# A change to a kernel

A Trainium2 kernel in raw Bass. Each change is traced through the code before it is run; then its result is given, and at the end why.

## The inputs

From the reference program:

~~~python
D_MODEL = 2048
BATCH = 1
SEQ = 2048
DEPTH = 1
CHUNK = 64
MEM_TOKENS = 256
MIX_WIDTH = D_MODEL
A_HEAD_DIM = 64
A_WIDTH = MIX_WIDTH // 2
A_HEADS = A_WIDTH // A_HEAD_DIM
A_KV_HEADS = max(1, A_HEADS // 8)
A_GROUP = A_HEADS // A_KV_HEADS
A_KV_WIDTH = A_KV_HEADS * A_HEAD_DIM
WINDOW = 128
WINDOW_CHUNKS = WINDOW // CHUNK
A_KEYS = WINDOW_CHUNKS * CHUNK
CONV_WIDTH = MIX_WIDTH // 4
CONV_TAPS = 3
MEM_HEADS = 4
MEM_WIDTH = MIX_WIDTH - A_WIDTH - CONV_WIDTH
MEM_HEAD_DIM = MEM_WIDTH // MEM_HEADS
N_BUCKETS = 32
MAX_DISTANCE = WINDOW
EPS = 1e-6
SPLIT_SIZES = (A_WIDTH, A_KV_WIDTH, A_KV_WIDTH, A_WIDTH,
               CONV_WIDTH, CONV_WIDTH, CONV_WIDTH, CONV_WIDTH,
               MEM_WIDTH, MEM_WIDTH)
IN_WIDTH = sum(SPLIT_SIZES)
kernel_name = "hymba_style_swa_sink_shortconv_memxattn_layer"
_drawn_inputs = setup_inputs
def setup_inputs(seed: int = 0) -> dict:
    key = jax.random.key(seed)
    ks = jax.random.split(key, 16)
    f32 = jnp.float32
    x = jax.random.normal(ks[0], (BATCH, SEQ, D_MODEL), f32)
    mem = jax.random.normal(ks[1], (BATCH, MEM_TOKENS, D_MODEL), f32)
    ln_gain = 1.0 + 0.02 * jax.random.normal(ks[2], (DEPTH, D_MODEL), f32)
    w_in = jax.random.normal(ks[3], (DEPTH, D_MODEL, IN_WIDTH), f32) * D_MODEL ** -0.5
    q_norm_a = 1.0 + 0.02 * jax.random.normal(ks[4], (DEPTH, A_HEAD_DIM), f32)
    k_norm_a = 1.0 + 0.02 * jax.random.normal(ks[5], (DEPTH, A_HEAD_DIM), f32)
    sinks = 0.5 * jax.random.normal(ks[6], (DEPTH, A_HEADS), f32)
    conv_w = jax.random.normal(ks[7], (DEPTH, CONV_TAPS, CONV_WIDTH), f32) * CONV_TAPS ** -0.5
    mem_ln_gain = 1.0 + 0.02 * jax.random.normal(ks[8], (DEPTH, D_MODEL), f32)
    w_mem_kv = jax.random.normal(ks[9], (DEPTH, D_MODEL, 2 * MEM_WIDTH), f32) * D_MODEL ** -0.5
    q_norm_m = 1.0 + 0.02 * jax.random.normal(ks[10], (DEPTH, MEM_HEAD_DIM), f32)
    k_norm_m = 1.0 + 0.02 * jax.random.normal(ks[11], (DEPTH, MEM_HEAD_DIM), f32)
    w_out = jax.random.normal(ks[12], (DEPTH, MIX_WIDTH, D_MODEL), f32) * MIX_WIDTH ** -0.5
    rel_bias = 0.5 * jax.random.normal(ks[13], (N_BUCKETS, A_HEADS), f32)
    return {"x": x, "mem": mem, "ln_gain": ln_gain, "w_in": w_in,
            "q_norm_a": q_norm_a, "k_norm_a": k_norm_a, "sinks": sinks, "conv_w": conv_w,
            "mem_ln_gain": mem_ln_gain, "w_mem_kv": w_mem_kv, "q_norm_m": q_norm_m,
            "k_norm_m": k_norm_m, "w_out": w_out, "rel_bias": rel_bias}
def setup_inputs(seed=0):
    import zlib
    import numpy as np
    out = dict(_drawn_inputs(seed))
    spreads = {}
    factors = {'ln_gain': 4.698,
     'q_norm_a': 57.51,
     'k_norm_a': 49.679,
     'sinks': 8.0,
     'mem_ln_gain': 41.3,
     'q_norm_m': 40.006,
     'k_norm_m': 40.375,
     'rel_bias': 8.0}
    for name, (base, spread) in spreads.items():
        noise = np.random.default_rng([zlib.crc32(name.encode()), seed]).standard_normal(out[name].shape)
        drawn = base * np.exp(spread * noise) if base else spread * noise
        out[name] = __import__('jax').numpy.asarray(drawn.astype(out[name].dtype))
    for name, factor in factors.items():
        out[name] = (out[name] * factor).astype(out[name].dtype)
    return out
~~~

## The kernel

This version passes the check below. Parts that the changes do not touch are left out, as marked.

~~~python
import math
from contextlib import ExitStack
import numpy as np
import concourse.bass as bass
from concourse import mybir
F32 = mybir.dt.float32
F32R = mybir.dt.float32r
ALU = mybir.AluOpType
ACT = mybir.ActivationFunctionType
AX = mybir.AxisListType
P = 128
D = 2048
SEQ = 2048
# ... lines 14 to 16 left out
KEYS = 2 * CHUNK
M_HEADS, M_HEAD = 4, 128
EPS = 1e-6
BUCKETS, MAX_DISTANCE = 32, 128
MASKED = -1e30
TOK = 512
GROUPS = SEQ // TOK
KT = D // P
TT = TOK // P
CHUNKS = TOK // CHUNK
SLOT = 1024
HALF = SLOT // 2
KV_SLOTS, SB_SLOTS = 4, 8
Q_A, KV_A, G_A, B_C, C_C, X_C, G_C, Q_M, G_M = 0, 1024, 1280, 2304, 2816, 3328, 3840, 4352, 4864
TOKEN_BLOCKS = ("KV", "QM", "QA0", "QA1")
BLOCKS = ["KV", "QM", "QA0", "QA1", "C", "X", "B", "GM", "GC"]
COLUMN = {"KV": KV_A, "QM": Q_M, "QA0": Q_A, "QA1": Q_A + 512, "C": C_C, "X": X_C, "B": B_C,
          "GM": G_M, "GC": G_C}
GATED = {"GM": (0, 3), "GC": (1, 2)}
LAST_GATES = 2
FLOW_SLOTS = KV_SLOTS + SB_SLOTS * (len(BLOCKS) - 1)
GATE_SLOT0 = FLOW_SLOTS
GROUP_SLOTS = GATE_SLOT0 + LAST_GATES * SB_SLOTS
MEM_SLOTS = 2 * SB_SLOTS
OUT_BASE = MEM_SLOTS + GROUPS * GROUP_SLOTS
USES = len(BLOCKS) + LAST_GATES
MEM_USES = 2
MEM_DONE = 2
# ... lines 45 to 66 stand in the diff
for _j, _b in enumerate(BLOCKS):
    _s += KV_SLOTS if _b == "KV" else SB_SLOTS
    LAST_SLOT[_s - 1] = (_j, _b)
FIRST_TURNS = [[]] * 5 + [[0], [1], [2], [3, 4], [5, 6], [7, 8], [9, 10], [11, 12], [13, 14], [15], []]
K_TURN_MEM = 12
BIAS_AT = 3
MEM_GAIN, GAIN, TAPS, NORMS, VECS = 0, KT, 2 * KT, 2 * KT + 12, 2 * KT + 16
REL = KEYS + CHUNK - 1
ROW = REL + 1
PRODUCTS = (("A11", "B11"), ("S2", "T2"), ("A12", "B21"), ("S3", "T3"), ("S1", "T1"), ("A22", "T4"),
            ("S4", "B22"))
T_ROW = {"T1": 0, "T3": 1, "T4": 2, "T2": 3}
OPENS = (0, 1, 4)
HALF_K = KT // 2
PRODUCT_SLOTS = 4
PAIR_SLOTS = len(PRODUCTS) * PRODUCT_SLOTS
PAIRS = 4
OUT_SLOTS = PAIRS * PAIR_SLOTS
# ... lines 85 to 104 stand in the diff
TAIL_LOADS = {81: 0, 82: 1, 83: 2}
def bucket_one_hot():
    rel = np.arange(REL) - (KEYS - 1)
    half, exact = BUCKETS // 2, BUCKETS // 4
    n = np.abs(rel)
    nf = np.maximum(n, 1).astype(np.float32)
    large = exact + (np.log(nf / np.float32(exact)) / np.float32(math.log(MAX_DISTANCE / exact))
                     * np.float32(half - exact)).astype(np.int32)
    bucket = np.where(rel > 0, half, 0) + np.where(n < exact, n, np.minimum(large, half - 1))
    return (np.arange(BUCKETS)[:, None] == bucket[None, :]).astype(np.float32)
def program(nc, x, mem, ln_gain, w_in, q_norm_a, k_norm_a, sinks, conv_w, mem_ln_gain, w_mem_kv,
            q_norm_m, k_norm_m, w_out, rel_bias, one_hot, bias_rows, mixed_rows, w_sums, out):
    x, mem, out = x[0], mem[0], out[0]
    w_in, w_mem_kv, w_out = w_in[0], w_mem_kv[0], w_out[0]
    ctx = ExitStack()
    with ctx:
        def sb(name, shape, dt=F32):
            return ctx.enter_context(nc.sbuf_tensor(name, shape, dt))
        def bank(name, shape):
            return ctx.enter_context(nc.psum_tensor(name, shape, F32))
        def sem(name):
            return ctx.enter_context(nc.semaphore(name))
        mix_at = -(-nc.sbuf_base // 32) * 32
        mix_hi = sb("mix_hi", [P, KT, TOK], F32R)
        mix_lo = sb("mix_lo", [P, KT, TOK], F32R)
        ungated = nc.alloc_sbuf_tensor_at("ungated", [P, KT, TOK], F32, offset=mix_at)
        early = nc.alloc_sbuf_tensor_at("early", [P, KT, TOK], F32, offset=mix_at + KT * TOK * 4)
        xt = sb("xt", [P, D])
# ... lines 133 to 143 left out
        stage = sb("stage", [P, TT, 512])
# ... lines 145 to 153 left out
        x_bufs = (xt, xt, x_far, xt)
        p1 = xt[:, :].rearrange("p (t c) -> p t c", t=TT)
        u2 = nc.alloc_sbuf_tensor_at("u2", [P, TT, 512], F32, offset=vals_at)
        u3 = nc.alloc_sbuf_tensor_at("u3", [P, TT, 512], F32, offset=u3_at)
# ... lines 158 to 187 left out
        neg_max = sb("neg_max", [P, 4])
        shift = sb("shift", [P, 4])
        sink_in = sb("sink_in", [P, 4])
        sink_exp = sb("sink_exp", [P, 4])
        total = sb("total", [P, 4])
        denom = sb("denom", [P, 4])
        inverse = sb("inverse", [P, 4])
        rel_tab = sb("rel_tab", [BUCKETS, 16])
        acc = [bank(f"acc{b}", [P, 512]) for b in range(4)]
        ps_s = bank("ps_s", [P, 512])
        ps_t = bank("ps_t", [P, 512])
        ps_o = bank("ps_o", [P, 512])
        ps_z = bank("ps_z", [P, 512])
        vecs_in = sem("vecs_in")
        vecs_turned = sem("vecs_turned")
        vecs_ready = sem("vecs_ready")
        c_dma = sem("c_dma")
        c_pool = sem("c_pool")
        c_dve = sem("c_dve")
        bias_mm = sem("bias_mm")
        bias_sb = sem("bias_sb")
        bias_out = sem("bias_out")
        bias_in = sem("bias_in")
        raw_in = [sem(f"raw_in{i}") for i in range(4)]
        hi_ready = sem("hi_ready")
        lo_ready = sem("lo_ready")
        half_used = sem("half_used")
        dense_done = sem("dense_done")
        bank_free = [sem(f"bank_free{b}") for b in range(4)]
        x_in = sem("x_in")
        first_in = [sem(f"first_in{i}") for i in range(2 + TT)]
        x_squares = sem("x_squares")
        x_meaned = sem("x_meaned")
        x_summed = sem("x_summed")
        x_scaled = sem("x_scaled")
        x_rstd = sem("x_rstd")
        x_turned = sem("x_turned")
        x_flipped = sem("x_flipped")
        x_hi = sem("x_hi")
        x_free = sem("x_free")
        carried = sem("carried")
        v_hi = sem("v_hi")
        v_ready = sem("v_ready")
        pt_high = sem("pt_high")
        o_low = sem("o_low")
        q_normed = sem("q_normed")
        q_turned = sem("q_turned")
        k_squared = sem("k_squared")
        k_summed = sem("k_summed")
        k_meaned = sem("k_meaned")
        k_rstd = sem("k_rstd")
        k_normed = sem("k_normed")
        k_turned = sem("k_turned")
        k_ready = sem("k_ready")
        mem_ready = sem("mem_ready")
        unmasked = sem("unmasked")
        q_squared = sem("q_squared")
        q_summed = sem("q_summed")
        q_meaned = sem("q_meaned")
        q_rstd = sem("q_rstd")
# ... lines 248 to 282 left out
        OUT_DONE = GROUPS * 3 * USES + MEM_DONE
# ... lines 284 to 289 left out
        def product_banks(r, i):
            one, other = (ps_s, ps_t, ps_o, ps_z), acc
            first = (one, other) if r % 2 == 0 else (other, one)
            return first[i % 2]
# ... lines 294 to 304 left out
        def out_block(r, token_half, column_half):
            row, col = (r // 2) * 1024 + 512 * token_half, (r % 2) * 1024 + 512 * column_half
            return slice(row, row + 512), slice(col, col + 512)
# ... lines 308 to 321 left out
        def q_blocks(kind):
            return slice(12, 16) if kind == 0 else slice(4 * kind - 4, 4 * kind)
        def next_rows(k):
            return early[:, :, :].rearrange("p (t a) c -> p t (a c)", t=TT)[:, :, P * k:P * k + P]
# ... lines 326 to 335 left out
        def _(sp):
            def weights(slot_mod, count, first, src):
                if not first:
# ... lines 339 to 341 left out
            def move_probs(g, u):
                sp.wait_ge(turned, g * UNITS + u + 3)
# ... lines 344 to 346 left out
            def vec(row, n, src):
                sp.dma_start(vec_rows[row:row + n, :], src).then_inc(vecs_in, 16)
# ... lines 349 to 358 left out
            for tile in range(TT):
# ... lines 360 to 382 left out
            for g in range(GROUPS):
# ... lines 384 to 405 left out
            sp.wait_ge(t_stored, 16 * 4 * GROUPS)
            for j in range(OUT_SLOTS):
# ... lines 408 to 411 left out
                else:
                    row = 1024 * (name[1] == "2") + 256 * s
                    col = 1024 * (r % 2) + 512 * (name[2] == "2")
                    src = w_out[row:row + 256, col:col + 512]
                weights(j % 4, OUT_BASE + j, False, src)
        @block.gpsimd
        def _(pool):
# ... lines 419 to 427 left out
                    at = 2 * (slot_mod % 2) + half
                    pool.wait_ge(hi_ready, 2 * count + half + 1)
                    nc.gpsimd.tensor_tensor(w_lo[:, at, :],
                                            raw[:, slot_mod, HALF * half:HALF * half + HALF],
                                            w_hi[:, at, :].bitcast(F32),
                                            ALU.subtract).then_inc(lo_ready, 1)
            def rsqrt(dst, src, n, mean, mean_count, done):
                pool.wait_ge(mean, mean_count)
                nc.gpsimd.tensor_tensor(dst, src, minus_half[:, 0:n], ALU.pow).then_inc(done, 1)
            def query_squares(g, kind, part):
                for b in (2 * part, 2 * part + 1):
                    pool.wait_ge(bank_free[b], g * USES + MEM_USES + kind + 2)
                b = 4 * (kind - 1) + 2 * part
                q = ungated[:, b:b + 2, :]
                nc.gpsimd.tensor_tensor(early[:, b:b + 2, :], q, q, ALU.mult).then_inc(q_squared, 1)
            def x_item(tile):
                rsqrt(x_scale[:, :], x_mean[:, 1:2], 1, x_meaned, tile + 1, x_rstd)
            x_item(0)
            x_item(1)
            low(0, 0)
            low(1, 1)
            for s in range(MEM_SLOTS):
                low((s + 2) % 4, s + 2)
                if s < TT:
                    x_item(2 + s)
                if s == SB_SLOTS:
                    rsqrt(k_scale[:, :], k_mean[:, :], 8, k_meaned, 1, k_rstd)
# ... lines 455 to 460 stand in the diff
                    if s in SQUARE_AT:
                        query_squares(g, *SQUARE_AT[s])
                    if s in RSQRT_AT:
                        kind, part = RSQRT_AT[s]
# ... lines 465 to 472 stand in the diff
                nc.gpsimd.tensor_tensor(to[:, t, :], to[:, t, :], stage[:, t, :],
                                        ALU.add).then_inc(resid_added, 1)
            for j in range(OUT_SLOTS):
                if j + 2 < OUT_SLOTS:
                    low((j + 2) % 4, OUT_BASE + j + 2)
                r, at = j // PAIR_SLOTS, j % PAIR_SLOTS
                if at in (9, 10):
                    for t in (2 * (at - 9), 2 * (at - 9) + 1):
                        add_resid(r, u2, t, t + 1, 16)
                if at in (18, 19):
                    for t in (2 * (at - 18), 2 * (at - 18) + 1):
                        add_resid(r, u3, t, 8 + t + 1, 48)
                if at in (21, 22):
                    for t in (2 * (at - 21), 2 * (at - 21) + 1):
                        add_resid(r, p1, t, 12, 64)
        @block.scalar
        def _(act):
            for tile in range(2):
                act.dma_start(first_rows(tile), mem[P * tile:P * tile + P, :].rearrange(
                    "p (k c) -> p k c", c=P)).then_inc(first_in[tile], 16)
            for s in (exped, probs_t_ready, o_ready):
                act.sem_inc(s, 1)
            for b in (2, 3):
                act.sem_inc(bank_free[b], MEM_USES)
            def high(slot_mod, count, early_slot=False):
                act.wait_ge(raw_in[slot_mod], (count - slot_mod) * 4 + 16)
                for half in range(2):
                    if not early_slot:
                        act.wait_ge(half_used, 2 * (count - 2) + half + 1)
                    nc.scalar.activation(w_hi[:, 2 * (slot_mod % 2) + half, :],
                                         raw[:, slot_mod, HALF * half:HALF * half + HALF],
                                         ACT.Copy).then_inc(hi_ready, 1)
            def x_load(g, n):
                if n == 2:
                    act.wait_ge(valued, (g + 1) * UNITS + 1)
                else:
                    act.wait_ge(x_flipped, g * TT + min(n, 2) + 1)
                row = (g + 1) * TOK + X_TILES[n] * P
                act.dma_start(x_bufs[n][:, :], x[row:row + P, :]).then_inc(x_in, 16)
            def first_square(tile, rows):
                if tile:
                    act.wait_ge(x_summed, tile)
                for q in range(4):
                    if tile or q:
                        act.wait_ge(x_squares, tile * 4 + q)
                    nc.scalar.activation(ps_z[:, :].rearrange("p (k c) -> p k c", c=P),
                                         rows[:, 4 * q:4 * q + 4, :], ACT.Square,
                                         accum_out=x_sq[:, q:q + 1]).then_inc(x_squares, 1)
            def x_square(g, n):
                tile = X_TILES[n]
                act.wait_ge(x_in, (g * TT + n) * 16 + 16)
                act.wait_ge(x_meaned, 2 + TT + g * TT + n)
                if tile == 2:
                    act.wait_ge(conv_step, (g + 1) * CONV_STEPS)
                else:
                    act.wait_ge(scored, g * UNITS + {3: 8, 0: 16, 1: 24}[tile])
                nc.scalar.activation(early[:, 4 * tile:4 * tile + 4, :].rearrange("p b t -> p (b t)"),
                                     x_bufs[n][:, :], ACT.Square,
                                     accum_out=x_sq[:, 0:1]).then_inc(x_squares, 1)
            def first_high(k):
                act.wait_ge(x_turned, 8 + k + 1)
                nc.scalar.activation(h_hi[:, k, :], turn_banks[k % 2][:, :], ACT.Copy,
                                     scale=gain[:, k:k + 1]).then_inc(x_hi, 1)
            def mem_high(quad):
                tile, q = quad % 2, quad // 2
                act.wait_ge(x_turned, quad + 1)
                for j in range(4):
                    k = 4 * q + j
                    hi = nc.scalar.activation(mix_hi[:, k, P * tile:P * tile + P],
                                              mem_banks[quad % 4][:, j * P:j * P + P],
                                              ACT.Copy, scale=mem_gain[:, k:k + 1])
                hi.then_inc(x_hi, 1)
            def h_high(g, k):
                act.wait_ge(x_flipped, g * TT + TT + 1)
                act.wait_ge(half_used, 2 * (MEM_SLOTS + (g + 1) * GROUP_SLOTS - SB_SLOTS) + k + 1)
                nc.scalar.activation(h_hi[:, k, :].rearrange("p (t c) -> p t c", c=P),
                                     next_rows(k), ACT.Copy,
                                     scale=gain[:, k:k + 1]).then_inc(x_hi, 1)
            def mix_store(g, m):
                quarter = (3, 2, 0, 1)[m]
                act.wait_ge(mixed, g * 16 + m * 4 + 5)
                act.dma_start(mixed_rows[4 * quarter:4 * quarter + 4, :, TOK * g:TOK * g + TOK]
                              .rearrange("b p t -> p b t"),
                              ungated[:, 4 * quarter:4 * quarter + 4, :]).then_inc(mix_stored, 16)
            def mix_load(c, blocks, landed):
                act.wait_ge(mix_stored, 16 * 4 * (GROUPS - 1))
# ... lines 559 to 577 left out
            def values_kv(g, slots):
                act.wait_ge(valued, g * UNITS + 1)
                act.wait_ge(x_flipped, g * TT + 1)
# ... lines 581 to 584 left out
                for t in range(TT):
# ... lines 586 to 617 left out
            def softmax_exp(g, u):
                U = g * UNITS + u
# ... lines 620 to 635 left out
            def probs_high(g, u):
                U = g * UNITS + u
# ... lines 638 to 641 left out
            def attention_out(g, u):
                U = g * UNITS + u
# ... lines 644 to 671 left out
            for s in range(MEM_SLOTS):
# ... lines 673 to 683 left out
                if s < TT:
# ... lines 685 to 692 left out
            def a_high(j, h):
# ... lines 694 to 705 left out
                else:
                    act.wait_ge(valued, GROUPS * UNITS + 1)
                nc.scalar.activation(a_hi[:, 2 * (j % 2) + h, :], a_source(j, h),
                                     ACT.Copy).then_inc(a_hi_ready, 1)
            for g in range(GROUPS):
                base = g * GROUP_SLOTS + MEM_SLOTS
                last = g == GROUPS - 1
                for s in range(GROUP_SLOTS):
# ... lines 714 to 724 left out
                    if s in VALUES_AT:
                        attention_out(g, VALUES_AT[s])
                    if s in SPLIT_AT:
                        probs_high(g, SPLIT_AT[s])
                    if s in SCORES_AT:
                        softmax_exp(g, SCORES_AT[s])
                    if s in T_STORE_AT:
                        t_store(g, T_STORE_AT[s])
                    if s in T_LOAD_AT:
                        t_load(g, T_LOAD_AT[s])
                    if s == MIX_STORE_NEXT and g:
                        mix_store(g - 1, 3)
                    if not last:
                        if s in MIX_STORE_AT:
                            mix_store(g, MIX_STORE_AT[s])
                        if s in X_LOAD_AT:
                            x_load(g, X_LOAD_AT[s])
                        if s in X_SQUARE_AT:
                            x_square(g, X_SQUARE_AT[s])
                    else:
                        if s in LAST_HALF_LOADS:
                            for quarter in LAST_HALF_LOADS[s]:
                                act.wait_ge(scored, GROUPS * UNITS)
                                act.wait_ge(conv_step, GROUPS * CONV_STEPS)
# ... lines 749 to 757 left out
            for j in range(OUT_SLOTS):
                r, at = j // PAIR_SLOTS, j % PAIR_SLOTS
                if at == 2:
                    act.wait_ge(mixed, GROUPS * 16 + 1)
# ... lines 762 to 769 left out
                if at == PRODUCT_SLOTS:
                    if r:
                        act.wait_ge(stored["c21"], 16 * r)
                    for t in range(TT):
# ... lines 774 to 801 left out
            for t in range(TT):
                act.wait_ge(sums_read, READS_A_PAIR * PAIRS - TT + t + 1)
# ... lines 804 to 808 left out
            act.wait_ge(stored["c12"], 16 * (PAIRS - 1 + TT))
        @block.vector
        def _(dve):
# ... lines 812 to 845 left out
            def x_mean_of(g, n):
                dve.wait_ge(x_squares, (2 + TT) * 4 + g * TT + n + 1)
                nc.vector.tensor_scalar(x_mean[:, 1:2], x_sq[:, 0:1], 1.0 / D, EPS,
                                        ALU.mult, ALU.add).then_inc(x_meaned, 1)
            def x_scale_of(g, n):
                dve.wait_ge(x_rstd, 2 + TT + g * TT + n + 1)
                rows = x_bufs[n][:, :]
                nc.vector.tensor_scalar(rows, rows, x_scale[:, 0:1], None,
                                        ALU.mult).then_inc(x_scaled, 1)
            def x_flip(g, n, first, end):
                dve.wait_ge(x_scaled, 2 + TT + g * TT + n + 1)
                tile = X_TILES[n]
                rows = x_bufs[n][:, :].rearrange("p (k c) -> p k c", c=P)
                flipped = early[:, 4 * tile:4 * tile + 4, :].rearrange("p b t -> p (b t)").rearrange(
                    "p (k c) -> p k c", c=P)
                for ij in range(first, end):
                    i, j = ij // 4, ij % 4
                    last = nc.vector.transpose(
                        flipped[32 * j:32 * j + 32, :, 32 * i:32 * i + 32],
                        rows[32 * i:32 * i + 32, :, 32 * j:32 * j + 32])
                if end == 16:
                    last.then_inc(x_flipped, 1)
# ... lines 868 to 910 left out
            def values_low(g, slots):
                v = vals[:, :, :, :, :].rearrange("p w a b c -> p w (a b c)").bitcast(F32)
                w = vals[:, :, :, :, :].rearrange("p w a b c -> p w (a b c)")
                for t in range(TT):
# ... lines 915 to 918 left out
                                            ALU.subtract).then_inc(bank_free[t], 1)
                for t in range(TT):
                    dve.wait_ge(bank_free[t], g * USES + MEM_USES + 1)
                    last = nc.vector.tensor_copy(w[64:128, 2 * t, :], v[0:64, 2 * t + 1, :])
                    if t < TT - 1:
                        nc.vector.tensor_copy(w[0:64, 2 * t + 2, :], v[64:128, 2 * t + 1, :])
                dve.wait_ge(carried, g + 1)
                nc.vector.tensor_copy(v_carry[64:128, :], v[64:128, CHUNKS - 1, :]
                                      ).then_inc(v_ready, 1)
            def memory_query_squares(g):
                for b in range(4):
                    dve.wait_ge(bank_free[b], g * USES + MEM_USES + 2)
                q = ungated[:, q_blocks(0), :]
                nc.vector.tensor_tensor(early[:, q_blocks(0), :], q, q,
                                        ALU.mult).then_inc(q_squared, 1)
            def query_means(g, kind):
                n = QCOLS[kind]
                sq = early[:, q_blocks(kind), :]
                dve.wait_ge(q_squared, g * 5 + STEPS[kind])
                nc.vector.tensor_reduce(
                    q_sq[:, 0:n], sq.rearrange("p t (h d) -> p (t h) d", h=n // 4), AX.X,
                    ALU.add).then_inc(q_summed, 1)
                dve.wait_ge(q_summed, g * 3 + kind + 1)
                nc.vector.tensor_scalar(q_mean[:, 0:n], q_sq[:, 0:n], n / 4 / 512, EPS,
                                        ALU.mult, ALU.add).then_inc(q_meaned, 1)
            def scale_queries(g, kind):
                n = QCOLS[kind]
                dve.wait_ge(q_rstd, g * 5 + STEPS[kind])
# ... lines 947 to 957 stand in the diff
                            to = cols[32 * j:32 * j + 32, :, 2 * part:2 * part + 2,
                                      32 * i:32 * i + 32]
                        else:
                            at, col = 64 * part + 32 * (j % 2), 64 * (j // 2) + 32 * (i % 2)
                            cols = a_queries(kind - 1).rearrange("p b (t e) q -> p e t b q", e=2)
                            to = cols[at:at + 32, i // 2, :, :, col:col + 32]
# ... lines 964 to 970 stand in the diff
                nc.vector.tensor_tensor(pt_lo[:, :],
                                        probs_t[:, u % 2, :, :].rearrange("p a q -> p (a q)"),
                                        pt_hi[:, :].bitcast(F32), ALU.subtract).then_inc(probs_t_ready, 1)
            def attention_sum(g, u):
                dve.wait_ge(o_low, g * 16 + u - 7)
                a, c = (u - 8) // 8, u % 8
                hi = ps_o[0:64, :].rearrange("p (h e b q) -> p h b e q", h=2, e=2, b=4)
                for h in range(2):
                    o = ungated[64 * h:64 * h + 64, 4 * a:4 * a + 4, CHUNK * c:CHUNK * c + CHUNK
# ... lines 980 to 985 stand in the diff
                dve.wait_ge(scored, U + 1)
                pb = probs[:, u % 2, :]
                if u < 8:
                    n, w = 2, 256
                    nc.vector.tensor_reduce(shift[:, 0:2],
                                            ps_s[:, :].rearrange("p (h k) -> p h k", h=2), AX.X,
                                            ALU.max, negate=True).then_inc(shifted, 1)
                    dve.wait_ge(exped, U + 2)
                    nc.vector.reciprocal(inverse[:, 0:2], total[:, 0:2]).then_inc(inverted, 1)
                else:
                    n, w = 4, KEYS
                    a, c = (u - 8) // 8, u % 8
                    dve.wait_ge(turned, U + 1)
                    for half in range(2):
                        last = nc.vector.tensor_tensor(
                            pb[:, 256 * half:256 * half + 256], pair_bank(2 * half)[:, 0:256],
                            bias[:, 4 * a + 2 * half:4 * a + 2 * half + 2, :].rearrange(
                                "p b k -> p (b k)"), ALU.add)
                    last.then_inc(biased, 1)
                    dve.wait_ge(biased, A + 1)
                    if c == 0:
                        dve.wait_ge(unmasked, min(g, 1) + 1)
                        prev = pb.rearrange("p (b k) -> p b k", b=4)[:, :, 0:CHUNK]
                        nc.vector.tensor_scalar(prev, prev, prev_mask[:, 0:1], None,
                                                ALU.add).then_inc(masked, 1)
                        dve.wait_ge(masked, g * 2 + a + 1)
                    nc.vector.tensor_reduce(neg_max[:, :], pb.rearrange("p (b k) -> p b k", b=4),
                                            AX.X, ALU.max, negate=True).then_inc(maxed, 1)
                    dve.wait_ge(maxed, A + 1)
                    nc.vector.tensor_tensor(shift[:, :], neg_max[:, :],
                                            neg_sink[:, 4 * a:4 * a + 4], ALU.min).then_inc(shifted, 1)
# ... lines 1017 to 1022 stand in the diff
                    dve.wait_ge(denom_ready, A + 1)
                    nc.vector.reciprocal(inverse[:, :], denom[:, :]).then_inc(inverted, 1)
                dve.wait_ge(inverted, U + 1)
                pv = pb.rearrange("p (b k) -> p b k", b=n)
                nc.vector.tensor_tensor(pv, pv, inverse[:, 0:n].unsqueeze(2).broadcast_to([P, n, w]),
                                        ALU.mult).then_inc(probs_ready, 1)
            def turn_probs(g, u):
                dve.wait_ge(probs_ready, g * UNITS + u + 1)
                if u >= 2:
                    dve.wait_ge(valued, g * UNITS + u)
                nc.vector.transpose(
                    blocks_t[:, u % 2, :, :].rearrange("p j (b a) -> p j b a", b=4),
                    probs[:, u % 2, :].rearrange("p (b c j) -> p j b c", b=4, j=4)
                    ).then_inc(turned, 1)
            def conv_block(g, b):
                u, y = early[:, 8 + b, :], ungated[:, 8 + b, :]
                done = g * CONV_STEPS + 3 * b
                def link(ins, n):
                    ins.then_inc(conv_step, 1)
                    dve.wait_ge(conv_step, done + n)
                link(nc.vector.tensor_scalar(y, u, taps[:, 2, b:b + 1], None, ALU.mult), 1)
                link(nc.vector.scalar_tensor_tensor(
                    out=y[:, 1:], in0=u[:, 0:TOK - 1], scalar=taps[:, 1, b:b + 1], in1=y[:, 1:],
                    op0=ALU.mult, op1=ALU.add), 2)
                link(nc.vector.scalar_tensor_tensor(
                    out=y[:, 2:], in0=u[:, 0:TOK - 2], scalar=taps[:, 0, b:b + 1], in1=y[:, 2:],
                    op0=ALU.mult, op1=ALU.add), 3)
# ... lines 1050 to 1063 left out
            def gate(g, m, quarter, units):
# ... lines 1065 to 1069 left out
                if units:
                    dve.wait_ge(o_ready, g * UNITS + units + 1)
# ... lines 1072 to 1105 left out
            for tile in range(2, 2 + TT):
# ... lines 1107 to 1160 left out
                for k in (k0, k0 + 1):
                    dve.wait_ge(s2_step, 16 * half + 2 * k0 + (k - k0) + 1)
                    nc.vector.tensor_tensor(low[:, k, :], low[:, k, :], low[:, HALF_K + k, :],
                                            ALU.add).then_inc(s2_step, 1)
            def combine(r, i):
                out_to, addend = {1: (u2, p1), 2: (stage, stage), 3: (u3, p1), 4: (u3, u3), 5: (p1, p1),
                                  6: (u2, u2)}[i]
                if i == 1:
                    dve.wait_ge(p1_kept, 4 * r + 4)
                    if r:
                        dve.wait_ge(stored["c12"], 16 * r)
                elif i == 2:
                    dve.wait_ge(stage_in, 64 * r + 32)
                elif i == 3 and r:
                    dve.wait_ge(stored["c22"], 16 * r)
                elif i == 4:
                    dve.wait_ge(resid_added, 12 * r + 8)
                elif i == 5:
                    dve.wait_ge(resid_added, 12 * r + 12)
                for t in range(TT):
                    product_stands(dve, r, i, t)
                    nc.vector.tensor_tensor(out_to[:, t, :], product_banks(r, i)[t][:, :],
                                            addend[:, t, :], ALU.add).then_inc(sums_read, 1)
            for g in range(GROUPS):
                base = g * GROUP_SLOTS + MEM_SLOTS
                last = g == GROUPS - 1
                for s in range(GROUP_SLOTS):
                    if last and s >= GROUP_SLOTS - 2:
# ... lines 1189 to 1195 stand in the diff
                        if s in H_SPLIT_AT:
                            for k in H_SPLIT_AT[s]:
                                h_low(g, k)
                    if s in LAST_SLOT:
                        evacuate(*LAST_SLOT[s], g, base + s + 1)
                    if s == KV_SLOTS:
                        def kv_raw():
                            dve.wait_ge(v_hi, g * 4 + 4)
                        key_means(stage[:, 2, :], stage[:, 3, :], A_HEAD, g + 2, kv_raw)
                        key_scale(stage[:, 2, :], 8, A_HEAD, g + 2)
                    if s == K_TURN_SLOT:
                        keys_in(g)
                    if s in VALUES_AT and VALUES_AT[s] >= 8:
                        attention_sum(g, VALUES_AT[s])
                    if s in SPLIT_AT:
                        probs_low(g, SPLIT_AT[s])
                    if s in SCORES_AT:
                        softmax(g, SCORES_AT[s])
                        turn_probs(g, SCORES_AT[s])
                    if s in SCALE_AT:
                        scale_queries(g, SCALE_AT[s])
                    if s in Q_TURN_AT:
                        turn_queries(g, *Q_TURN_AT[s])
                    if s in MEAN_AT:
                        if MEAN_AT[s] == 0:
                            memory_query_squares(g)
                        query_means(g, MEAN_AT[s])
                    if s in CONV_AT:
                        if CONV_AT[s] == 0:
                            for b in range(4):
                                dve.wait_ge(bank_free[b], g * USES + MEM_USES + 6)
                        conv_block(g, CONV_AT[s])
                        if CONV_AT[s] == 3:
                            conv_edges(g)
# ... lines 1230 to 1237 stand in the diff
                        n = 1 if s == GROUP_SLOTS - 1 else 0
                        gate(g, n + 2, n, UNITS)
                if g == 0:
                    nc.vector.memset(prev_mask[:, :], 0.0).then_inc(unmasked, 1)
                if not last:
                    for k in H_SPLIT_END:
                        h_low(g, k)
            for j in range(OUT_SLOTS):
                r, at = j // PAIR_SLOTS, j % PAIR_SLOTS
                if at in COMBINE_AT and (j or at):
                    i = COMBINE_AT[at]
                    combine(r - (i == 6), i)
                if j + 2 < OUT_SLOTS:
                    for h in range(2):
                        a_sum(j + 2, h)
                    for h in range(2):
                        a_low(j + 2, h)
                if r < 2 and at < PRODUCT_SLOTS:
                    if r == 0:
                        dve.wait_ge(tail_in[at], 32)
                        dve.wait_ge(mix_in[0], 64)
                        s2_tiles(0, 2 * at)
                    else:
                        dve.wait_ge(mix_in[2], 64)
                        s2_tiles(1, 2 * at)
            combine(PAIRS - 1, 6)
        @block.tensor
        def _(pe):
# ... lines 1266 to 1271 left out
            def split_product(dst, st, mv, first, last):
                nc.tensor.matmul(dst, st[0], mv[0], start=first, stop=False)
# ... lines 1274 to 1315 left out
            def product_slot(j):
# ... lines 1317 to 1320 left out
                for h in range(2):
# ... lines 1322 to 1324 left out
                    for t in range(TT):
# ... lines 1326 to 1329 left out
                        first = s == h == 0 and i in OPENS
                        nc.tensor.matmul(banks[t][:, :], a_hi[:, at, cols], w_hi[:, at, :],
                                         start=first, stop=False, skip_group_check=True)
# ... lines 1333 to 1341 left out
            def before_product(r, i, t):
# ... lines 1343 to 1348 left out
                elif i == 0:
                    pe.wait_ge(o_ready, GROUPS * UNITS + 1)
                else:
                    pe.wait_ge(bank_free[t], GROUPS * USES + MEM_USES)
# ... lines 1353 to 1361 left out
            def first_turn(k):
                pe.wait_ge(x_scaled, 2 + TT)
                pe.wait_ge(x_free, 8 + k - 1)
                for t in range(TT):
# ... lines 1366 to 1368 left out
            def scores(g, u):
                pe.wait_ge(exped, g * UNITS + u + 1)
# ... lines 1371 to 1393 left out
            def values(g, u):
                U = g * UNITS + u
# ... lines 1396 to 1417 left out
            def turn_keys(g):
                pe.wait_ge(k_normed, g + 2)
                pe.wait_ge(x_free, 8 + KT)
                for t in range(TT):
# ... lines 1422 to 1447 left out
            for g in range(GROUPS):
                base = g * GROUP_SLOTS + MEM_SLOTS
                at = 0
                for j, name in enumerate(BLOCKS):
                    uses = g * USES + MEM_USES + j
                    for s in range(KV_SLOTS if name == "KV" else SB_SLOTS):
                        if at < KV_SLOTS:
                            pe.wait_ge(x_free, 8 + g * KT + 4 * at + 4)
                        if name == "KV":
                            token_slot(s, KV_SLOTS, at % 2, base + at, uses, h_hi, h_lo, TT)
                        elif name in TOKEN_BLOCKS:
                            token_slot(s, SB_SLOTS, at % 2, base + at, uses, h_hi, h_lo, TT)
                        else:
                            feature_slot(s, at % 2, base + at, uses)
                        if at in VALUES_AT:
                            values(g, VALUES_AT[at])
                        if at in SCORES_AT:
                            scores(g, SCORES_AT[at])
# ... lines 1466 to 1468 left out
                for n in range(LAST_GATES):
                    for s in range(SB_SLOTS):
                        at = GATE_SLOT0 + n * SB_SLOTS + s
                        feature_slot(s, at % 2, base + at, g * USES + n + MEM_USES + len(BLOCKS))
                        if at in VALUES_AT:
                            values(g, VALUES_AT[at])
# ... lines 1475 to 1478 left out
def kernel(**inputs):
# ... lines 1480 to 1483 left out
    for name in _INS:
        a = np.ascontiguousarray(inputs[name])
        arrays[f"in_{name}"] = a
        args.append(nc.dram_tensor(f"in_{name}", a.shape, F32, kind="ExternalInput").ap())
    a = bucket_one_hot()
    arrays["one_hot"] = a
    args.append(nc.dram_tensor("one_hot", a.shape, F32, kind="ExternalInput").ap())
    args.append(nc.dram_tensor("bias_rows", (16, CHUNK, ROW), F32, kind="Internal").ap())
    args.append(nc.dram_tensor("mixed_rows", (KT, P, SEQ), F32, kind="Internal").ap())
    args.append(nc.dram_tensor("w_sums", (2, 4, D // 2, 512), F32, kind="Internal").ap())
    args.append(nc.dram_tensor("out", (1, SEQ, D), F32, kind="ExternalOutput").ap())
    program(nc, *args)
    return run_bass_kernel_spmd(nc, [arrays], core_ids=[0]).results[0]["out"]
~~~

## The check

Each version is built for the chip and then run in the instruction-level simulator with its race detector on. The run must end, and the outputs must be finite and agree with the reference within bounds. A version can fail by a data race, a semaphore race, a deadlock, NaN or inf, wrong values, a read of memory that it has not written, or a refusal by the build. The simulator fills memory that was never written with NaN and refuses most reads of bytes that still belong to an earlier tile.

## Change 1, to the kernel above

~~~diff
--- before.py
+++ after.py
@@ -45,22 +45,22 @@
 DONE = 3 * USES
 UNITS = 24
 FLOW0 = KV_SLOTS + SB_SLOTS
-SQUARE_AT = {FLOW0 + 8: (1, 0), FLOW0 + 9: (1, 1), FLOW0 + 17: (2, 0), FLOW0 + 18: (2, 1)}
-MEAN_AT = {FLOW0: 0, FLOW0 + 9: 1, FLOW0 + 19: 2}
+SQUARE_AT = {FLOW0 + 8: (1, 0), FLOW0 + 9: (1, 1), FLOW0 + 16: (2, 0), FLOW0 + 17: (2, 1)}
+MEAN_AT = {FLOW0: 0, FLOW0 + 9: 1, FLOW0 + 18: 2}
 RSQRT_AT = {FLOW0: (0, 0), FLOW0 + 11: (1, 0), FLOW0 + 12: (1, 1),
-            FLOW0 + 22: (2, 0), FLOW0 + 23: (2, 1)}
-SCALE_AT = {FLOW0 + 1: 0, FLOW0 + 12: 1, FLOW0 + 25: 2}
-Q_TURN_AT = {FLOW0 + 1: (0, 0, (0, 4)), FLOW0 + 2: (0, 1, (0, 4)),
-             FLOW0 + 13: (1, 0, (0, 4)), FLOW0 + 14: (1, 1, (0, 4)),
-             FLOW0 + 28: (2, 0, (0, 2)), FLOW0 + 29: (2, 0, (2, 4)),
-             FLOW0 + 30: (2, 1, (0, 2)), FLOW0 + 33: (2, 1, (2, 4))}
+            FLOW0 + 19: (2, 0), FLOW0 + 20: (2, 1)}
+SCALE_AT = {FLOW0 + 1: 0, FLOW0 + 12: 1, FLOW0 + 20: 2}
+Q_TURN_AT = {FLOW0 + 1: (0, 0, 0, 4), FLOW0 + 2: (0, 1, 0, 4),
+             FLOW0 + 13: (1, 0, 0, 4), FLOW0 + 14: (1, 1, 0, 4), FLOW0 + 33: (2, 1, 2, 4)}
+Q_TURN_UNIT = {10: (2, 0, 0, 1), 11: (2, 0, 1, 2), 12: (2, 0, 2, 3), 13: (2, 0, 3, 4),
+               14: (2, 1, 0, 1), 15: (2, 1, 1, 2)}
 K_TURN_SLOT = 6
 SCORES_AT = {FLOW0 + 5 + u: u for u in range(8)}
 SCORES_AT.update({FLOW0 + 17 + 2 * u: 8 + u for u in range(8)})
 SCORES_AT.update({FLOW0 + 39 + 2 * u: 16 + u for u in range(8)})
 MOVE_AT = {s + 6: u for s, u in SCORES_AT.items()}
 SPLIT_AT = {s + 2: u for s, u in SCORES_AT.items() if u >= 8}
-VALUES_AT = {s + 3: u for s, u in SCORES_AT.items()}
+VALUES_AT = {s + 3 + (u == UNITS - 1): u for s, u in SCORES_AT.items()}
 CONV_AT = {FLOW0 + 34 + b: b for b in range(4)}
 LAST_SLOT = {}
 _s = 0
@@ -85,20 +85,20 @@
 COMBINE_AT = {8: 1, 13: 2, 16: 3, 20: 4, 24: 5, 0: 6}
 READS_A_PAIR = 4 * (len(PRODUCTS) - 1)
 X_TILES = (3, 0, 2, 1)
-X_LOAD_AT = {24: 0, 38: 1, 69: 2, 72: 3}
-X_SQUARE_AT = {27: 0, 44: 1, 71: 2, 74: 3}
-X_MEAN_AT = {28: 0, 45: 1, 71: 2, 74: 3}
-X_RSQRT_AT = {28: 0, 46: 1, 72: 2, 75: 3}
-X_SCALE_AT = {29: 0, 53: 1, 72: 2, 75: 3}
-X_FLIP_AT = {29: (0, 0, 6), 31: (0, 6, 10), 35: (0, 10, 13), 37: (0, 13, 16),
-             70: (1, 0, 6), 71: (1, 6, 13), 72: (1, 13, 16),
-             73: (2, 0, 7), 74: (2, 7, 16),
-             76: (3, 0, 6), 77: (3, 6, 13), 78: (3, 13, 16)}
+X_LOAD_AT = {38: 0, 66: 1, 70: 2, 72: 3}
+X_SQUARE_AT = {44: 0, 68: 1, 72: 2, 74: 3}
+X_MEAN_AT = {45: 0, 68: 1, 72: 2, 74: 3}
+X_RSQRT_AT = {46: 0, 69: 1, 73: 2, 75: 3}
+X_SCALE_AT = {50: 0, 69: 1, 73: 2, 76: 3}
+X_FLIP_UNIT = {16 + n: (0, 2 * n, 2 * n + 2) for n in range(8)}
+X_FLIP_AT = {70: (1, 0, 6), 71: (1, 6, 13), 72: (1, 13, 16),
+             73: (2, 0, 5), 74: (2, 5, 12), 76: (2, 12, 16),
+             77: (3, 0, 8), 78: (3, 8, 16)}
 H_SPLIT_AT = {79: (0, 1, 2, 3), 80: (4, 5, 6), 81: (7, 8, 9), 82: (10, 11), 83: (12, 13)}
 H_SPLIT_END = (14, 15)
-T_LOAD_AT = {7: 0, 12: 1, 31: 2, 47: 3}
-T_SUM_AT = {9: 0, 28: 1, 36: 2, 54: 3}
-T_STORE_AT = {10: 0, 29: 1, 37: 2, 55: 3}
+T_LOAD_AT = {7: 0, 12: 1, 19: 2, 25: 3}
+T_SUM_AT = {9: 0, 18: 1, 22: 2, 28: 3}
+T_STORE_AT = {10: 0, 19: 1, 23: 2, 29: 3}
 MIX_STORE_AT = {63: 0, 71: 1, 79: 2}
 MIX_STORE_NEXT = 3
 LAST_HALF_LOADS = {70: (0, 2), 71: (1, 3)}
@@ -455,6 +455,8 @@
             for g in range(GROUPS):
                 base = g * GROUP_SLOTS + MEM_SLOTS
                 for s in range(GROUP_SLOTS):
+                    if s in X_RSQRT_AT and g < GROUPS - 1:
+                        x_item(2 + TT + g * TT + X_RSQRT_AT[s])
                     low((s + 2) % 4, base + s + 2)
                     if s == KV_SLOTS:
                         rsqrt(k_scale[:, :], k_mean[:, :], 8, k_meaned, g + 2, k_rstd)
@@ -465,8 +467,6 @@
                         cols = slice(16 * part, 16 * part + 16)
                         rsqrt(q_scale[:, cols], q_mean[:, cols], 16, q_meaned, g * 3 + kind + 1,
                               q_rstd)
-                    if s in X_RSQRT_AT and g < GROUPS - 1:
-                        x_item(2 + TT + g * TT + X_RSQRT_AT[s])
             def add_resid(r, to, t, made, loaded):
                 pool.wait_ge(sums_read, READS_A_PAIR * r + made)
                 pool.wait_ge(stage_in, 64 * r + loaded)
@@ -947,11 +947,11 @@
                 q = ungated[:, q_blocks(kind), :].rearrange("p t (h d) -> p (t h) d", h=n // 4)
                 nc.vector.tensor_tensor(q, q, q_scale[:, 0:n].unsqueeze(2).broadcast_to(
                     [P, n, 2048 // n]), ALU.mult).then_inc(q_normed, 1)
-            def turn_queries(g, kind, part, rows_in):
-                if part == 0 and rows_in[0] == 0:
+            def turn_queries(g, kind, part, first, end):
+                if part == 0 and first == 0:
                     dve.wait_ge(q_normed, g * 3 + kind + 1)
                 rows = ungated[:, q_blocks(kind), :].rearrange("p t (b c) -> p t b c", c=P)
-                for i in range(*rows_in):
+                for i in range(first, end):
                     for j in range(4):
                         if kind == 0:
                             cols = early[:, q_blocks(0), :].rearrange("p b (t q) -> p t b q", q=P)
@@ -964,7 +964,7 @@
                         last = nc.vector.transpose(
                             to, rows[32 * i:32 * i + 32, :, 2 * part:2 * part + 2,
                                      32 * j:32 * j + 32])
-                if rows_in[1] == 4:
+                if end == 4:
                     last.then_inc(q_turned, 1)
             def probs_low(g, u):
                 dve.wait_ge(pt_high, g * 16 + u - 7)
@@ -980,6 +980,11 @@
                                 ].rearrange("p b (e q) -> p b e q", e=2)
                     last = nc.vector.tensor_tensor(o, hi[:, h], o, ALU.add)
                 last.then_inc(o_ready, 1)
+            def beside_exp(g, u):
+                if u in Q_TURN_UNIT:
+                    turn_queries(g, *Q_TURN_UNIT[u])
+                if u in X_FLIP_UNIT and g < GROUPS - 1:
+                    x_flip(g, *X_FLIP_UNIT[u])
             def softmax(g, u):
                 U = g * UNITS + u
                 A = g * 16 + u - 8
@@ -1017,6 +1022,7 @@
                     dve.wait_ge(shifted, U + 1)
                     nc.vector.tensor_tensor(sink_in[:, :], sink[:, 4 * a:4 * a + 4], shift[:, :],
                                             ALU.add).then_inc(sink_ready, 1)
+                    beside_exp(g, u)
                     dve.wait_ge(exped, U + 2)
                     nc.vector.tensor_tensor(denom[:, :], total[:, :], sink_exp[:, :],
                                             ALU.add).then_inc(denom_ready, 1)
@@ -1189,7 +1195,7 @@
                         for h in range(2):
                             a_low(s - GROUP_SLOTS + 2, h)
                     if not last:
-                        if s in X_FLIP_AT and s >= 70:
+                        if s in X_FLIP_AT:
                             x_flip(g, *X_FLIP_AT[s])
                         if s in X_SCALE_AT:
                             x_scale_of(g, X_SCALE_AT[s])
@@ -1230,8 +1236,6 @@
                     if s in T_SUM_AT:
                         t_sums(g, T_SUM_AT[s])
                     if not last:
-                        if s in X_FLIP_AT and s < 70:
-                            x_flip(g, *X_FLIP_AT[s])
                         if s in X_MEAN_AT:
                             x_mean_of(g, X_MEAN_AT[s])
                     if s in (GATE_SLOT0 + SB_SLOTS - 1, GROUP_SLOTS - 1):
~~~

### Trace

**Step 1. The diff, hunk by hunk.**
- Slot tables: the second query half (kind 2) moves earlier in `SQUARE_AT`, `MEAN_AT`, `RSQRT_AT`, `SCALE_AT`. Its turns, but for the last one at `FLOW0 + 33`, go to `Q_TURN_UNIT`, keyed by unit. `VALUES_AT` shifts unit 23 by one slot. Semaphores: q_squared, q_summed, q_meaned, q_rstd, q_normed, q_turned; buffer `early`.
- `X_*` tables: x loads, squares, means, rsqrts, scales and flips get new slots, and tile 3's flips (entry n=0) go to `X_FLIP_UNIT`. `T_*` tables move too. Buffers xt, x_far, early; semaphores x_in, x_squares, x_meaned, x_rstd, x_scaled, x_flipped.
- Pool: `x_item` moves ahead of `low` in its slot.
- `turn_queries`: the argument pair becomes `first, end`.
- `beside_exp`: new, called in `softmax` between `sink_ready` and the `exped` wait.
- Vector loop: the early flip call loses `s >= 70`, and the late call for `s < 70` is removed.

**Step 2. Constants.** FLOW_SLOTS = 4 + 8·8 = 68, GATE_SLOT0 = 68, GROUP_SLOTS = 84, FLOW0 = 12. `SCORES_AT`: units 0–7 at 17–24, units 8–15 at 29, 31, …, 43, units 16–23 at 51, 53, …, 65.

**Step 3. Kind 2 queries.** Block QA1 takes slots 20–27 and is evacuated by Activation at slot 27. Pool squares at 28 and 29 behind `pool.wait_ge(bank_free[b], g * USES + MEM_USES + kind + 2)`. Vector means at 30, Pool rsqrts at 31 and 32, Vector scales at 32. Could the scale at 32 wait for Pool work that itself needs later Vector work? Pool's slot 32 first does `low` for slot 34, which needs ACT's `high`, which needs `half_used` from PE slot 32. PE slot 32 needs unit 8's probabilities, whose low part Vector makes at slot 31. No printed line in that chain asks for Vector work after 32.

**Step 4. Kind 2 turns.** Units 10–15 run at 33, 35, 37, 39, 41, 43: (2,0) rows 0,1,2,3, then (2,1) rows 0,1. Slot 45 does (2,1) rows 2–4. Every i is covered once. `if end == 4` fires for unit 13 and for slot 45, so q_turned still gets two increments. The q_normed wait, at part 0, first 0, falls in unit 10, after the scale at 32. The body of `a_queries` is left out, so the destination's exact bytes cannot be confirmed. `x_square`'s waits on scored 16 and 24 suggest `early[:, 0:4]` and `early[:, 4:8]`; the squares in 4:8 are reduced at slot 30, before any turn.

**Step 5. Values for unit 23.** It is now at 69, inside PE's gate loop, which also tests `if at in VALUES_AT`. ACT `x_load` n=2 at slot 70 waits `valued, (g + 1) * UNITS + 1`, and the Vector sum at 69 is ahead of the gate at 75. The slots are consistent.

**Step 6. x entry n=0 (tile 3).** Load at ACT 38, square 44, mean 45, Pool rsqrt 46, scale 50. Flips are in units 16–23, two ij each: (0,0,2) at slot 51 … (0,14,16) at slot 65. The wait is x_scaled ≥ 2+TT+g·TT+1, which is 7 for g=0, and the scale at 50 supplies it. `end == 16` at slot 65 raises x_flipped. The region `early[:, 12:16]` was last needed by memory scores, closed by `scored ≥ g*UNITS + 8` in `x_square`. The guard `g < GROUPS - 1` keeps the last group out.

**Step 7. x entry n=1 (tile 0).** ACT load at 66 waits x_flipped g·TT+2, met by slot 65. Square 68, Vector mean 68, Pool rsqrt 69 (ahead of `low`), Vector scale 69, flips at 70, 71, 72. At 69 no flip is due, so the scale comes first. x_scaled reaches 8 for g=0, and the flip's wait at 70 is 6+0+1+1 = 8. It holds.

**Step 8. x entry n=2 (tile 2).** ACT load at 70, square at 72, Vector mean at 72, Pool rsqrt at 73. Then both `X_SCALE_AT` and `X_FLIP_AT` name slot 73: `73: 2` and `73: (2, 0, 5)`. Does the scale come before the flip inside the slot? The Vector loop reads:
`if s in X_FLIP_AT:` / `x_flip(g, *X_FLIP_AT[s])` / `if s in X_SCALE_AT:` / `x_scale_of(g, X_SCALE_AT[s])`.
The flip is issued first. Its first line is `dve.wait_ge(x_scaled, 2 + TT + g * TT + n + 1)`. For g=0, n=2 that is 4+2+0+2+1 = 9.

**Step 9. Who can bring x_scaled to 9?** The opening phase gives 2+TT = 6, agreeing with PE's `pe.wait_ge(x_scaled, 2 + TT)`; its increments stand in left-out lines. Slot 50 gives 7, slot 69 gives 8. The ninth comes from `x_scale_of(0, 2)`: `.then_inc(x_scaled, 1)`, on Vector and directly behind the waiting flip. A wait blocks its own queue, which the Trainium skill (PSUM page) calls strict FIFO for VectorE, so the scale can never issue. ACT and Pool raise x_in, x_squares, x_rstd; neither raises x_scaled in the printed code.

Before the change the scale stood at 72 and its flip at 73, so the same code order was harmless. Flips and scales shared slot 29 only for n=0, whose flip was called late through the `s < 70` branch that is now deleted.

**Step 10. What follows the stall.** Vector stops in group 0 at slot 73. Pool's `x_item` for n=2 can still run, since the mean came at slot 72. ACT's later square at 74 needs `x_meaned`, already given, and `x_in` for load 3, which x_flipped from slot 72 released. Its mean is on Vector and never comes. Evacuation of the gate block at slot 75 never happens, so PE starves as well.

**Step 11. Remaining places, briefly.** n=3: mean 74, rsqrt 75, scale 76, flips at 77 and 78, so scale precedes flip. Slot 76's flip (2,12,16) only needs n=2. Pool's `x_item` ahead of `low` waits for means at 45, 68, 72, 74 against Pool slots 46, 69, 73, 75, each one slot later. The bodies of `t_load`, `t_sums` and `t_store` are left out, so their moved slots stay undecided.

**Step 12. Weighing.** The slot 73 stall is independent of schedule: a wait and its only increment lie on one queue in the wrong order. The t moves are merely unseen and would have to show a fault earlier in group 0 to be met first. No operand or shape change gives the build a reason to refuse. The forecast is a hang in group 0, with Vector waiting for x_scaled 9.

Verdict before the run: it deadlocks (chance of passing: 3 in 100).

### Result

The version failed with a semaphore race.

~~~text
SemaphoreRace: Activation (I-4609) waits for semaphore $122 x_in >= 48, which can be met by Activation (I-4592) (incremented it to 48) and also by Activation (I-4606) (incremented it to 64): on hardware the wait may pass after either.
~~~

## Trying a fix

The message concerns `x_square(0, 2)`: its wait is (0·TT+2)·16+16 = 48 on x_in. I-4592, which brings 48, is likely load 2 from slot 70; I-4606, which brings 64, load 3. The change left `72: 3` in `X_LOAD_AT` and put `72: 2` in `X_SQUARE_AT`, and Activation calls `x_load` first, so load 3 is in flight before the wait. Its increment is ordered neither after the wait nor after load 2's. Formerly square 2 stood at 71. A repair must issue the wait before load 3; calling `x_square` first does so and keeps the tables. The same slip stands on Vector at slot 73, found in steps 8 and 9: flip 2 precedes scale 2. Calling `x_scale_of` first mends it. Loads and squares share no other slot.

~~~diff
--- before.py
+++ after.py
@@ -738,8 +738,8 @@
                         if s in MIX_STORE_AT:
                             mix_store(g, MIX_STORE_AT[s])
+                        if s in X_SQUARE_AT:
+                            x_square(g, X_SQUARE_AT[s])
                         if s in X_LOAD_AT:
                             x_load(g, X_LOAD_AT[s])
-                        if s in X_SQUARE_AT:
-                            x_square(g, X_SQUARE_AT[s])
                     else:
                         if s in LAST_HALF_LOADS:
@@ -1196,8 +1196,8 @@
                             a_low(s - GROUP_SLOTS + 2, h)
                     if not last:
+                        if s in X_SCALE_AT:
+                            x_scale_of(g, X_SCALE_AT[s])
                         if s in X_FLIP_AT:
                             x_flip(g, *X_FLIP_AT[s])
-                        if s in X_SCALE_AT:
-                            x_scale_of(g, X_SCALE_AT[s])
                         if s in H_SPLIT_AT:
                             for k in H_SPLIT_AT[s]:
~~~

Load 3 now follows the wait for 48 in Activation's order, and scale 2 brings x_scaled to 9 before flip 2 waits for it. At slot 76 scale 3 on xt now precedes the last flip of x_far; its x_rstd comes from Pool slot 75, so no cycle appears. The counts are unchanged. The moved `T_*` slots rest on left-out bodies and could still hide a fault, but their order is kept, so a pass is more likely. Chance of passing: 77 in 100.

The patched version passed the check.

The run confirms the two swaps together; neither was run alone, and the patched version was not run on a chip. The patch cures the race: Activation waits for 48 before it issues load 3. It gives up the overlap of loads 2 and 3. "A repair must issue the wait before load 3" is too strong: a semaphore of load 2's own would also separate the counts. The counts 48 and 64 in the message mark loads 2 and 3 by the printed `x_load` and `x_square`. That the `T_*` slots are sound rested on left-out lines.

## Why change 1 failed

A wait for less than the total of two DMAs that share a semaphore proves the first has landed only if the second is issued after the wait, or is otherwise ordered after the first's increments. The message names the two increments that can meet the wait, and the Trainium skill's DMA page gives the hardware side: engines finish independently, and a later DMA's increments can fill an earlier one's count. The square could read stale rows of `x_far`, so a chip is exposed too; not run.

The trace in hindsight. Step 8 left the race out. It wrote "ACT load at 70, square at 72" and moved on to Vector without asking whether load 2 alone can meet the square's wait on `x_in`. Step 10 even noted that x_flipped from slot 72 releases load 3, but never asked whether load 2 had landed. Writing down both increments and the threshold in Activation's own order would have shown the race.

The stall of steps 8 and 9 is real in the code. It is met later, because the mean at Vector slot 72 needs the square behind the racing wait. Step 12 therefore misranked it by not looking for an earlier fault among the printed x tables. The hang itself was not run.

To carry over. When a change moves slots of DMA loads that share one semaphore, list issues and waits in the queue's own order, including two calls in one slot, and check that no later load is issued before an earlier one's wait unless something orders their completion.
